# A change to a kernel

A Trainium2 kernel in raw Bass. Each change is traced through the code before it is run; then its result is given, and at the end why.

## The inputs

From the reference program:

~~~python
D_MODEL = 1024
BATCH = 1
SEQ = 512
DEPTH = 1
GRID_W = 64
N_MEM = 256
HEAD_DIM = 64
MIX_WIDTH = D_MODEL
POOL_WIDTH = MIX_WIDTH // 4
POOL_WINDOWS = (2, 4, 8, 16)
POOL_GROUP = POOL_WIDTH // len(POOL_WINDOWS)
MLSTM_WIDTH = MIX_WIDTH // 4
MLSTM_HEADS = MLSTM_WIDTH // HEAD_DIM
MLSTM_CHUNK = 128
MLSTM_CONV = 5
ATTN_Q_WIDTH = MIX_WIDTH // 2
ATTN_Q_HEADS = ATTN_Q_WIDTH // HEAD_DIM
ATTN_KV_HEADS = ATTN_Q_HEADS // 4
ATTN_KV_WIDTH = ATTN_KV_HEADS * HEAD_DIM
Q_BLOCK = 128
ROPE_THETA = 10000.0
IN_SPLITS = (POOL_WIDTH, MLSTM_WIDTH, MLSTM_WIDTH, MLSTM_WIDTH, MLSTM_WIDTH,
             2 * MLSTM_HEADS, 2 * MLSTM_HEADS, ATTN_Q_WIDTH, ATTN_KV_WIDTH, ATTN_KV_WIDTH)
IN_COLS = sum(IN_SPLITS)
CA_HEADS = 4
CA_WIDTH = D_MODEL // 2
CA_HEAD_DIM = CA_WIDTH // CA_HEADS
N_EXPERTS = 16
EC_CAPACITY_FACTOR = 2
D_FF_EXPERT = 2 * D_MODEL
EPS = 1e-6
F32 = jnp.float32
CTX_LEN = 256
MLA_HEADS = 8
MLA_NOPE = 64
MLA_ROPE = 32
MLA_V = 64
Q_LORA = 256
KV_LORA = 128
def setup_inputs(seed=0):
    out = dict(first_inputs(seed))
    for name, value in second_inputs(seed + 1).items():
        if name != "x":
            out[name + "_2"] = value
    return out
def setup_inputs(seed=0):
    import zlib
    import numpy as np
    out = dict(_drawn_inputs(seed))
    spreads = {}
    factors = {'mlstm_norm_g': 3.433,
     'q_norm_g': 8.0,
     'k_norm_g': 8.0,
     'norm_mem_g': 5.406,
     'ctx_2': 5.752,
     'b_mod_2': 8.0,
     'norm_g_2': 8.0,
     'g_cq_2': 8.0,
     'w_uq_2': 5.453,
     'g_ckv_2': 8.0,
     'rpb_2': 55.545}
    for name, (base, spread) in spreads.items():
        noise = np.random.default_rng([zlib.crc32(name.encode()), seed]).standard_normal(out[name].shape)
        drawn = base * np.exp(spread * noise) if base else spread * noise
        out[name] = jnp.asarray(drawn.astype(out[name].dtype))
    for name, factor in factors.items():
        out[name] = (out[name] * factor).astype(out[name].dtype)
    return out
~~~

## The kernel

This version passes the check below. Parts that the changes do not touch are left out, as marked.

~~~python
import math
from contextlib import ExitStack
import numpy as np
import concourse.bass as bass
from concourse import mybir
F32 = mybir.dt.float32
F32R = mybir.dt.float32r
ACT = mybir.ActivationFunctionType
ALU = mybir.AluOpType
AX = mybir.AxisListType.X
P = 128
D = 1024
KD = D // P
S = 512
T = S // P
N_MEM = 256
HD = 64
GRID_W = 64
# ... lines 19 to 33 left out
CTX = 256
NTOK = S + CTX
KT2 = NTOK // P
MLA_H, NOPE, ROPE = 8, 64, 32
QK_MLA = NOPE + ROPE
Q_LORA, KV_LORA = 256, 128
NA_H, NA_KR, NA_KC = 8, 8, 16
ROPE_THETA = 10000.0
BANK = 512
NBANK = 8
SLOT = 4096
# ... lines 45 to 60 left out
    row, col = (tok // GRID_W).astype(np.float32), (tok % GRID_W).astype(np.float32)
# ... lines 62 to 79 left out
        self.psum = psum
# ... lines 81 to 83 left out
        self.next = 0
    def take(self, n):
        return [self.take_at(None) for _ in range(n)]
    def take_at(self, bank):
        if bank is None:
            bank = self.next
            self.next = (bank + 1) % NBANK
        g = self.used[bank] * NBANK + bank
        self.used[bank] += 1
        return g
    def last(self, bank):
        return (self.used[bank] - 1) * NBANK + bank
    def at(self, g):
        return self.psum[:, g % NBANK, :]
    def acquire(self, pe, g):
        if g >= NBANK:
            pe.wait_ge(self.free_sem[g % NBANK], g // NBANK)
    def filled(self, ins, g):
        ins.then_inc(self.full_sem[g % NBANK], 1)
    def full(self, eng, g):
        eng.wait_ge(self.full_sem[g % NBANK], g // NBANK + 1)
    def release(self, ins, g):
        ins.then_inc(self.free_sem[g % NBANK], 1)
    def drained(self, eng, g):
        eng.wait_ge(self.free_sem[g % NBANK], g // NBANK + 1)
def build(nc, a, out):
    ctx = ExitStack()
    pe, act, dve, pool, sp = nc.tensor, nc.scalar, nc.vector, nc.gpsimd, nc.sync
    with ctx:
        sems = {}
        def sem(name):
            if name not in sems:
                sems[name] = ctx.enter_context(nc.semaphore(name))
            return sems[name]
        def sb(name, cols, parts=P):
            return ctx.enter_context(nc.sbuf_tensor(name, [parts, cols], F32))
        psum = ctx.enter_context(nc.psum_tensor("psum", [P, NBANK, BANK], F32))
        B = Banks(nc, ctx, psum)
# ... lines 122 to 125 left out
        W = sb("work_area", 10304)
        extra = sb("extra", SLOT)
# ... lines 128 to 144 left out
        def cut(base, o, *dims, parts=P):
            n = int(np.prod(dims))
            v = base[0:parts, o:o + n]
            if len(dims) == 2:
                v = v.rearrange("p (a b) -> p a b", a=dims[0])
            if len(dims) == 3:
                v = v.rearrange("p (a b c) -> p a b c", a=dims[0], b=dims[1])
            return v
        def slot(s):
            return ring[:, s * SLOT:(s + 1) * SLOT]
        ident = const[:, C_ID:C_ID + P]
        ones = const[:, C_ONE:C_ONE + P]
# ... lines 157 to 162 left out
        columns = sm(n_rows)
# ... lines 164 to 168 left out
        g_cq_col, g_ckv_col = column["g_cq_2"], column["g_ckv_2"]
# ... lines 170 to 182 left out
        def link(ins):
            n_dve[0] += 1
            ins.then_inc(dve_step, 1)
            dve.wait_ge(dve_step, n_dve[0])
        pool_step = sem("pool_step")
        n_pool = [0]
        def pool_link(ins):
            n_pool[0] += 1
            ins.then_inc(pool_step, 1)
            pool.wait_ge(pool_step, n_pool[0])
# ... lines 193 to 220 left out
        rows = W[0:n_rows, 2048:2048 + P]
# ... lines 222 to 287 left out
        oaT = cut(slot(6), 0, 4, S)
        kn_hi = rounded("kn_hi", 6 * SLOT + 2048, MLA_H // 2, NTOK)
        kn_lo = rounded("kn_lo", 6 * SLOT + 2048 + MLA_H // 2 * NTOK, MLA_H // 2, NTOK)
        kr_parts = rounded("kr_parts", 3072, NTOK, base=extra_at)
        qn_hi, qn_lo = rounded("qn_hi", 0, MLA_H // 2, S, base=hn_at), rounded("qn_lo", 2048, MLA_H // 2, S, base=hn_at)
        qr_parts = rounded("qr_parts", 5 * SLOT, MLA_H, S)
        kr_copies = hn_flat[:, 3072:3072 + KT2 * 3 * ROPE].rearrange("p (t i c) -> p t i c", t=KT2, i=3)
        q_rope = cut(hn_flat, 2048, T, MLA_H, ROPE)
        q_copies = slot(2)[:, 0:T * MLA_H * 3 * ROPE].rearrange("p (t h i c) -> p t h i c", t=T, h=MLA_H, i=3)
        ckv = cut(extra, 2048, KT2, KV_LORA + ROPE)
        va = cut(W, 0, KT2, MLA_H * HD)
        ckvT = W[:, 3072:3840]
        uq = cut(W, 4096, 2, MLA_H * QK_MLA)
        ukv = cut(W, 5632, MLA_H, NOPE + HD)
# ... lines 302 to 309 stand in the diff
        kbT = cut(ring, 6 * SLOT + 2048, 4, S)
        vb = cut(ring, 6 * SLOT + 5120, T, NA_H * HD)
        na_table = W[:, na_at:na_zero].rearrange("p (e h c) -> p e h c", e=2, h=NA_H)
        pt_na = [cut(slot(5), i * 2048, T, S) for i in range(2)]
# ... lines 314 to 330 left out
        def by_rows(v, lo=0, hi=GRID_H):
# ... lines 332 to 334 left out
        def copy(eng, o, i, scale=None, bias=None):
            if eng is act:
                kw = {}
                if scale is not None:
                    kw["scale"] = scale
                if bias is not None:
                    kw["bias"] = bias
                return act.activation(o, i, ACT.Identity, **kw)
            if scale is None and bias is None:
                return dve.tensor_copy(o, i)
            if scale is None:
                return dve.tensor_scalar(o, i, bias, None, ALU.add)
            if bias is None:
                return dve.tensor_scalar(o, i, scale, None, ALU.mult)
            return dve.tensor_scalar(o, i, scale, bias, ALU.mult, ALU.add)
# ... lines 350 to 353 left out
        def rms_rows(src, dst, tiles, width, mark):
# ... lines 355 to 358 left out
            turn, rows = norms
# ... lines 360 to 365 left out
            def on_dve():
                dve.wait_ge(squared, rows)
                dve.tensor_scalar(ms, ss, 1.0 / width, EPS, ALU.mult, ALU.add).then_inc(mean_ready, 1)
# ... lines 369 to 373 left out
        def add_norm(groups, src, dst, mark, arrived=None):
# ... lines 375 to 400 left out
        def three_passes(g, o, w, x, weights_move=False):
            pairs = []
            for k in range(w[0].shape[1]):
                (wh, wl), (xh, xl) = ([half[:, k, :] for half in v] for v in (w, x))
                for a_, b_ in ((wh, xh), (wh, xl), (wl, xh)):
                    pairs.append((b_, a_) if weights_move else (a_, b_))
            B.filled(product(g, o, pairs), g)
        def turn_tiles(groups, src, mark, tiles=range(T)):
# ... lines 409 to 415 left out
        def drain_tiles(eng, groups, dst, scale, bias=None):
# ... lines 417 to 424 left out
        def product(g, o, pairs):
            for i, (l, r) in enumerate(pairs):
                ins = pe.matmul(o, l, r, start=(i == 0), stop=(i == len(pairs) - 1))
            return ins
# ... lines 429 to 437 left out
        def drain_rows(eng, groups, tiles, dst, scale=None, bias=None):
# ... lines 439 to 448 left out
        def drain(eng, g, o, i, scale=None, bias=None):
# ... lines 450 to 452 left out
        def plan_attention(heads, step):
            nj = len(heads[0])
            quarter = T // nj
            units = [(c, part * quarter + q, j) for c in range(len(heads)) for part in range(nj)
                     for q in range(quarter) for j in range(nj)]
            n, order, turned, n_out = len(units), [], 0, 0
            for i in range(0, n + step * LAG, step):
                order += [("S", u) for u in range(i, min(i + step, n))]
                while turned < min(i + step - LAG, n) or (i + step >= n + step * LAG and turned < n):
                    order.append(("T", turned))
                    turned += 1
                while (n_out + 1) * T + O_LATER <= turned or (turned == n and n_out < n // T):
# ... lines 465 to 480 stand in the diff
                return flat[:, o:o + width]
            def turn_at(m):
                return psum[:, TURN_BANKS[m % len(TURN_BANKS)], 0:per_turn * P]
# ... lines 484 to 493 stand in the diff
            def taken_by(e, m):
                return base[e] + sum(turner(i) is e for i in range(m + 1))
            base = dict(turns_before)
            turns_before[pe] += n_pieces
# ... lines 498 to 505 left out
            entry = [B.last(b) for b in range(OUT_BANK)]
            g_out = [B.take_at(OUT_BANK) for n in range(len(units) // T)]
            if outs is not None:
# ... lines 509 to 527 stand in the diff
                        pe.wait_ge(taken[e], taken_by(e, m - len(TURN_BANKS)))
                    for k in range(per_turn):
                        ins = pe.transpose(turn_at(m)[:, k * P:(k + 1) * P],
                                           weights_from(pbuf[u % np_], m % banks_each * per_turn + k), ident)
                    ins.then_inc(turned, 1)
            def out_pe(n):
                g, c = g_out[n], units[n * T][0]
                B.acquire(pe, g)
                if late:
                    pe.wait_ge(sem("at_recip"), recips_done + n + 1)
                    for u in range(T):
                        q, j = u // nj, u % nj
                        pe.matmul(B.at(g)[j * dv:(j + 1) * dv, cols + q * P:cols + (q + 1) * P],
                                  group_recip(n)[:, u:u + 1].to_broadcast([P, dv]), ident, start=True, stop=True,
                                  skip_group_check=True)
                for e in set(turners):
                    pe.wait_ge(taken[e], taken_by(e, (n + 1) * T * banks_each - 1))
                pieces = [v_at(heads[c][j], units[n * T][1]) for j in range(nj)]
# ... lines 546 to 562 left out
            def take_turns(eng, u):
                n, q, j = u // T, u % T // nj, u % nj
                for m in range(banks_each):
                    piece = u * banks_each + m
                    if turner(piece) is eng:
                        if n >= len(ptbuf):
                            B.full(eng, g_out[n - len(ptbuf)])
                        eng.wait_ge(turned, base[pe] + piece + 1)
                        dst = turns_at(n)[:, j, m * per_turn:(m + 1) * per_turn, q * P:(q + 1) * P]
                        copy(eng, dst, turn_at(piece).rearrange("p (k q) -> p k q", k=per_turn)).then_inc(taken[eng], 1)
# ... lines 573 to 579 stand in the diff
                                act.wait_ge(turned, base[pe] + (i - np_ + 1) * banks_each)
                            act.activation(p, score_at(i), ACT.Exp, bias=neg_max(i), accum_out=sums(i)).then_inc(exped, 1)
                        else:
                            act.activation(p, p, ACT.Exp, scale=-1.0, bias=neg_max(i), accum_out=sums(i)).then_inc(exped, 1)
                        if (act, i) in besides:
                            besides[act, i]()
                    elif kind == "T":
# ... lines 587 to 603 stand in the diff
                            if i >= np_:
                                dve.wait_ge(turned, base[pe] + (i - np_ + 1) * banks_each)
                            v, kinds = bias(heads[c][j], qt)
                            dve.tensor_tensor_reduce(
                                out=kinds(pbuf[i % np_]), in0=kinds(score_at(i)), in1=v, scale=-1.0, scalar=-2 * NEG,
                                op0=ALU.add, op1=ALU.min, accum_out=neg_max(i)).then_inc(maxed, 1)
# ... lines 610 to 620 left out
                    else:
                        c, qt, _ = units[i * T]
# ... lines 623 to 631 left out
            def at(lo, hi):
                return lambda score: score[:, lo:hi]
            return lambda h, qt: [(at(lo, hi), k(h)) for lo, hi, k in parts]
        def values_at(v, n, cols):
            return lambda h, qt: [(v(h, k), k, 0, cols) for k in range(n)]
        def scaled_out(dst, whole):
            def out(c, q, r, o, g):
                v = dst(c, q)
                if len(v.shape) > 2:
                    r, o = rows_of(r), rows_of(o)
                link(dve.tensor_tensor(v, r, v, ALU.mult) if whole else dve.tensor_copy(v, r))
                B.release(dve.tensor_tensor(v, o, v, ALU.mult), g)
            return out
# ... lines 645 to 1550 left out
        HOME = (0, 1, 2, 0, 1, 0, 1, 0, 1, 0)
# ... lines 1552 to 1567 left out
        PART = dict(lora=0, za=1, kb=5, qb=9, zb=13, vb=17, g=21)
        w_rounded, w_split = sem("w_rounded"), sem("w_split")
        def round_part(i, used=None):
            b, c, n, high = parts[i]
            act.wait_ge(block_loaded[HOME[b]], loads_until(b))
            if used is not None:
                B.full(act, used)
            act.activation(high[:], block_view(b)[:, :, c:c + n], ACT.Identity).then_inc(w_rounded, 1)
        def rest_of_parts(lo, hi):
            for i in range(lo, hi):
                b, c, n, high = parts[i]
                pool.wait_ge(w_rounded, i + 1)
                pool.tensor_tensor(block_lo(b)[:, :, c:c + n], block_view(b)[:, :, c:c + n],
                                   high[:].bitcast(F32), ALU.subtract).then_inc(w_split, 1)
# ... lines 1582 to 1586 left out
        def load_blocks(lo, hi):
            for b in range(lo, hi):
                before = [i for i in range(b) if HOME[i] == HOME[b]]
# ... lines 1590 to 1648 left out
        def two_norms_dve():
# ... lines 1650 to 1659 left out
            dve.tensor_scalar(means2[:, T:], means2[:, T:], 1.0 / D, EPS, ALU.mult, ALU.add).then_inc(sem("x_means"), 1)
# ... lines 1661 to 1671 left out
        h2_rounded, h2_split = sem("h2_rounded"), sem("h2_split")
        def x2_split(eng):
            tile = lambda v, t: v[:, :, t * P:(t + 1) * P]
            for t in range(T + 1):
                if t < T:
                    drain_tiles(eng, g_x2[2 * t:2 * t + 2], tile(h2T, t), mod[:, KD:, 0], mod[:, 0:KD, 0])
                    if eng is act:
                        for g in g_x2[2 * t:2 * t + 2]:
                            B.drained(act, g)
                        act.activation(tile(h2_hi, t), tile(h2T, t), ACT.Identity).then_inc(h2_rounded, 1)
                        if t == 1:
                            round_part(PART["za"])
                if eng is dve and t >= 1:
                    dve.wait_ge(h2_rounded, t)
                    dve.tensor_tensor(tile(h2_lo, t - 1), tile(h2T, t - 1), tile(h2_hi, t - 1).bitcast(F32),
                                      ALU.subtract).then_inc(h2_split, 1)
        h2 = (h2_hi, h2_lo)
# ... lines 1689 to 1695 stand in the diff
            for t, g in enumerate(g_lora):
# ... lines 1697 to 1708 stand in the diff
            for c in range(1, 4):
                round_part(PART["za"] + c)
            for t, g in enumerate(g_lora):
                B.full(act, g)
                act.activation(cq[:, t, :], B.at(g)[:, N_CKV:N_LORA], ACT.Identity)
                B.release(copy(act, ckv[:, t, :], B.at(g)[:, 0:N_CKV]), g)
            for g in g_lora:
                B.drained(act, g)
# ... lines 1717 to 1722 stand in the diff
            x1, x2 = v[:, :, :, 0, :], v[:, :, :, 1, :]
            n = v.shape[1]
# ... lines 1725 to 1732 left out
        def mla_in_dve():
            norm_kv_dve()
            kr = ckv[:, 0:T, KV_LORA:].rearrange("p t (a x f) -> p t a x f", a=2, x=2)
# ... lines 1736 to 1772 stand in the diff
                for t in (2 * i, 2 * i + 1):
                    ins = product(g, B.at(g)[:, t % 2 * 256:t % 2 * 256 + 256].rearrange("p (h c) -> p h c", h=MLA_H),
# ... lines 1775 to 1780 stand in the diff
                for j in range(2):
# ... lines 1782 to 1799 stand in the diff
                for t in range(T):
# ... lines 1801 to 1883 stand in the diff
                half, t = i // T, i % T
                for n in (2 * half, 2 * half + 1):
                    part(PART["vb"] + n)
                high = part_hi[:, 2 - 2 * half:4 - 2 * half].rearrange("p q k c -> p k q c")
                low = block_lo(BLOCK["vb"])[:, :, 256 * half:256 * (half + 1)].rearrange("p k (q c) -> p k q c", q=2)
# ... lines 1889 to 1897 stand in the diff
                    round_part(PART["qb"] + c, g)
            for c, g in enumerate(g_qb):
                if (g % 2 == 0) == (eng is act):
# ... lines 1901 to 1918 left out
        def na_keys(h, qt):
            keys = lambda t: kbT[odd(h), h // 2, t * P:(t + 1) * P]
# ... lines 1921 to 1935 left out
        na_pe, na_act, na_dve, g_na_end = attention(
            pairs2, S, lambda h, qt: qbT[odd(h), h // 2, SHIFT + qt * P:SHIFT + (qt + 1) * P], na_keys, na_values, HD, p_na, pt_na,
            scaled_out(lambda i, q: obT[:, i, SHIFT + q.start:SHIFT + q.stop], True), step=2, bias=na_bias,
            besides={(act, 24): lambda: round_part(PART["g"])})
        def na_table_dve():
            B.drained(dve, g_mla_end)
# ... lines 1942 to 1952 left out
        out_parts = [(oaT, oa_hi[:], oa_lo[:], None, g_na_end), (obT[:, :, 0:S], ob_hi[:], ob_lo[:][:, :, 0:S], (sem("ob_wrapped"), 1), g_na_end)]
        OUT_A, OUT_B, OUT_W = {}, {}, {}
        def wab_part(i, w, w_lo, landed, groups, name):
            index = (OUT_A, OUT_B)[name == "b"]
# ... lines 1957 to 2189 left out
        def na_cells():
            B.drained(sp, g_columns[0])
            sp.wait_ge(sem("na_filled"), 16)
            for r in range(GRID_H):
                rows = rpb_turned[:].rearrange("c (h r) -> c h r", h=NA_H)[:, :, NA_KR - 1 - r:2 * NA_KR - 1 - r]
                sp.dma_start(na_dram[0, r, :, 15:31, :].rearrange("h c r -> c h r"), rows[7:23]).then_inc(sem("na_cells"), 16)
                sp.dma_start(na_dram[1, r, :, 8:39, :].rearrange("h c r -> c h r"), rows).then_inc(sem("na_cells"), 16)
        N_CELLS = 2 * GRID_H
        def second_loads():
# ... lines 2199 to 2206 left out
            sp.dma_start(uq, a["w_uq_2"][0].rearrange("(k p) c -> p k c", p=P)).then_inc(sem("up_in"), 16)
            sp.dma_start(ukv, a["w_ukv_2"][0].rearrange("p (h c) -> p h c", h=MLA_H)).then_inc(sem("up_in"), 16)
# ... lines 2209 to 2211 left out
            for w in range(NA_KC):
                first = NA_KC - 1 - w
# ... lines 2214 to 2229 left out
        def _(_):
# ... lines 2231 to 2238 left out
        def _(_):
# ... lines 2240 to 2254 left out
            mlstm_norm_pool()
            rest_of_ymix(4, 5, 6, 2, 3, 7)
            ca_wo_pool()
# ... lines 2258 to 2264 stand in the diff
            rest_of_parts(PART["g"] + 12, len(parts))
            rest_of_out_parts(2, len(out_parts))
        @block.tensor
        def _(_):
# ... lines 2269 to 2286 left out
            route_pe()
            experts_pe()
            turn2_pe()
# ... lines 2290 to 2296 stand in the diff
            na_pe()
            y_pe()
        @block.scalar
        def _(_):
# ... lines 2301 to 2348 left out
        def _(_):
# ... lines 2350 to 2406 left out
~~~

## The check

Each version is built for the chip and then run in the instruction-level simulator with its race detector on. The run must end, and the outputs must be finite and agree with the reference within bounds. A version can fail by a data race, a semaphore race, a deadlock, NaN or inf, wrong values, a read of memory that it has not written, or a refusal by the build. The simulator fills memory that was never written with NaN and refuses most reads of bytes that still belong to an earlier tile. The race detector takes semaphore waits and drains, with what follows from them, as order. Queue order serves between TensorE's matmuls and transposes, except in the row-tile case below; on another engine it does not order a compute instruction's write after an earlier compute instruction's read, whatever the distance. It also counts as data races, when nothing orders them, two engines on one PSUM bank and 32-partition quadrant, reads included; two matmuls from different row tiles of one tiling mode into one bank and quadrant; and two Pool instructions in which different Q7 cores both read or both write the same 16 partitions, the cores being counted from each operand's start partition. A wait on an engine's compute instruction covers its earlier compute instructions. Most reads of SBUF or PSUM bytes last written under another tensor's name are refused, padding included.

## Change 1, to the kernel above

~~~diff
--- before.py
+++ after.py
@@ -302,8 +302,10 @@
         cq = cut(W, 6656, T, Q_LORA)
         cqT = cut(W, 7680, 2, S)
         rope2_t = [cut(W, 8704 + i * 128, MLA_H, 2, 8) for i in range(2)]
-        pt_mla = [cut(W, 3072, KT2, S), cut(slot(2), 0, KT2, S)]
-        p_mla = [W[:, 6144 + i * NTOK:6144 + (i + 1) * NTOK] for i in range(4)]
+        N_PT = 4
+        pt_mla = [cut(W, 3072 + i * 2 * S, 2, S) for i in range(N_PT)]
+        pt_sums = [cut(W, 3072 + (N_PT + i) * 2 * S, 2, S) for i in range(2)]
+        recip_mla, max_mla = extra[:, 2048:2048 + S], cut(extra, 2048 + S, T, 2 * ROPE)
         na_at, na_zero = 2048, 6144
         qbT = cut(W, 6400, 4, QB)
         obT = cut(hn_flat, 0, 4, QB)
@@ -465,16 +467,15 @@
                     order.append(("O", n_out))
                     n_out += 1
             return nj, units, order
-        units_before, turns_before = [0, 0], {act: 0, dve: 0, pe: 0}
+        units_before, turns_before = {"scored": 0, "exped": 0, "maxed": 0, "recips": 0}, {act: 0, dve: 0, pe: 0}
         at_recip = sm(8)
         def attention(heads, width, q_at, k_at, v_at, dv, pbuf, ptbuf, o_out, step=1, late=True, turners=(act, dve), bias=None,
-                      turned_from=None, besides={}, outs=None, passes=None):
+                      turned_from=None, besides={}, outs=None):
             nkt, np_ = width // P, len(pbuf)
             nj, units, order = plan_attention(heads, step)
             cols = S // nj
             flat = psum[:].rearrange("p b c -> p (b c)")
             banks_each = -(-width // BANK)
-            score_passes = passes or (lambda h, qt: [(at, [(q_at(h, qt), keys)]) for at, keys in k_at(h, qt)])
             n_scores, per_turn = SCORE_BANKS // banks_each, nkt // banks_each
             def score_at(u):
                 o = (u % n_scores) * banks_each * BANK
@@ -484,10 +485,11 @@
             scored, exped, maxed, normed = sem("at_scores"), sem("at_exp"), sem("at_max"), sem("at_weights")
             turned = sem("at_turned")
             taken = {act: sem("at_taken_act"), dve: sem("at_taken_dve")}
-            before = units_before[0]
-            recips_done = units_before[1] // T
-            units_before[0] += len(units)
-            units_before[1] += len(units) if late else 0
+            scored_before, exped_before, maxed_before = (units_before[n] for n in ("scored", "exped", "maxed"))
+            recips_done = units_before["recips"]
+            for name in ("scored", "exped", "maxed"):
+                units_before[name] += len(units)
+            units_before["recips"] += len(units) // T if late else 0
             n_pieces = len(units) * banks_each
             weights_from = turned_from or (lambda p, k: p[:, k * P:(k + 1) * P])
             turner = lambda m: turners[m % len(turners)]
@@ -509,19 +511,18 @@
                 outs += g_out
             B.next = 0
             def scores_pe(first):
-                pieces = [score_passes(heads[units[u][0]][units[u][2]], units[u][1]) for u in range(first, first + step)]
-                for s, (_, sides) in enumerate(pieces[0]):
-                    for m in range(len(sides)):
-                        for u in range(first, first + step):
-                            if s == 0 and m == 0 and u >= n_scores:
-                                pe.wait_ge(exped, before + u - n_scores + 1)
-                            at, sides = pieces[u - first][s]
-                            queries, keys = sides[m]
-                            ins = pe.matmul(at(score_at(u)), queries, keys, start=(m == 0), stop=(m == len(sides) - 1))
-                            if s == len(pieces[0]) - 1 and m == len(sides) - 1:
-                                ins.then_inc(scored, 1)
+                pieces = [k_at(heads[units[u][0]][units[u][2]], units[u][1]) for u in range(first, first + step)]
+                for s in range(len(pieces[0])):
+                    for u in range(first, first + step):
+                        c, qt, j = units[u]
+                        if s == 0 and u >= n_scores:
+                            pe.wait_ge(exped, exped_before + u - n_scores + 1)
+                        at, keys = pieces[u - first][s]
+                        ins = pe.matmul(at(score_at(u)), q_at(heads[c][j], qt), keys, start=True, stop=True)
+                        if s == len(pieces[0]) - 1:
+                            ins.then_inc(scored, 1)
             def turn_pe(u):
-                pe.wait_ge(*((exped, before + u + 1) if late else (normed, u + 1)))
+                pe.wait_ge(*((exped, exped_before + u + 1) if late else (normed, u + 1)))
                 for m in range(u * banks_each, (u + 1) * banks_each):
                     if m >= len(TURN_BANKS):
                         e = turner(m - len(TURN_BANKS))
@@ -573,7 +574,7 @@
             def on_act():
                 for kind, i in order:
                     if kind == "S":
-                        act.wait_ge(maxed, before + i + 1)
+                        act.wait_ge(maxed, maxed_before + i + 1)
                         p = pbuf[i % np_]
                         if bias is None:
                             if i >= np_:
@@ -587,17 +588,17 @@
                         take_turns(act, i)
             def on_dve():
                 def divide(i):
-                    dve.wait_ge(exped, before + i + 1)
+                    dve.wait_ge(exped, exped_before + i + 1)
                     r = group_recip(i // T)[:, i % T:i % T + 1]
                     link(dve.reciprocal(r, sums(i)))
                     dve.tensor_scalar(pbuf[i % np_], pbuf[i % np_], r, None, ALU.mult).then_inc(normed, 1)
                 def recips(n):
-                    dve.wait_ge(exped, before + (n + 1) * T)
+                    dve.wait_ge(exped, exped_before + (n + 1) * T)
                     dve.reciprocal(group_recip(n), group_sums(n)).then_inc(sem("at_recip"), 1)
                 for kind, i in order:
                     if kind == "S":
                         c, qt, j = units[i]
-                        dve.wait_ge(scored, before + i + 1)
+                        dve.wait_ge(scored, scored_before + i + 1)
                         if bias is None:
                             dve.tensor_reduce(neg_max(i), score_at(i), AX, ALU.max, negate=True).then_inc(maxed, 1)
                         else:
@@ -1689,7 +1690,9 @@
         def tokens(t):
             return [v[:, :, t * P:(t + 1) * P] for v in h2]
         g_lora = B.take(T)
-        g_za = B.take(4)
+        g_za = B.take(3)
+        g_cqT = B.take(2)
+        g_za += B.take(1)
         last_of_block.update({BLOCK["lora"]: g_lora[-1], BLOCK["za"]: g_za[-1]})
         def mla_in_pe():
             w = part(PART["lora"])
@@ -1697,12 +1700,19 @@
                 pe.wait_ge(h2_split, t + 1)
                 B.acquire(pe, g)
                 three_passes(g, B.at(g)[:, 0:N_LORA], w, tokens(t), weights_move=True)
-            channels_pe("za", g_za)
-        def channels_pe(name, groups):
-            for c, g in enumerate(groups):
+            channels_pe("za", g_za, range(3))
+            pe.wait_ge(sem("cq_n"), T)
+            for c, g in enumerate(g_cqT):
+                B.acquire(pe, g)
+                for t in range(T):
+                    ins = pe.transpose(B.at(g)[:, t * P:(t + 1) * P], cq[:, t, c * P:(c + 1) * P], ident)
+                B.filled(ins, g)
+            channels_pe("za", g_za, (3,))
+        def channels_pe(name, groups, chunks=range(4)):
+            for c in chunks:
                 w = part(PART[name] + c)
-                B.acquire(pe, g)
-                three_passes(g, B.at(g), w, h2)
+                B.acquire(pe, groups[c])
+                three_passes(groups[c], B.at(groups[c]), w, h2)
         norm_kv_act, norm_kv_dve = rms_rows(ckv[:, :, 0:KV_LORA], ckv[:, :, 0:KV_LORA], KT2, KV_LORA, sem("ckv_n"))
         norm_q_act, norm_q_dve = rms_rows(cq, cq, T, Q_LORA, sem("cq_n"))
         def mla_in_act():
@@ -1717,6 +1727,10 @@
             norm_kv_act(junk=cut(hn_flat, 1024, KT2, KV_LORA))
             norm_q_act(junk=cut(hn_flat, 2048, T, Q_LORA))
             for c, g in enumerate(g_za):
+                if c == 3:
+                    for i, gt in enumerate(g_cqT):
+                        B.full(act, gt)
+                        B.release(copy(act, cqT[:, i, :], B.at(gt), g_cq_col[:, i:i + 1]), gt)
                 B.full(act, g)
                 B.release(act.activation(oaT[:, c, :], B.at(g), ACT.Silu), g)
         def rotate_halves(v, cos, sin, done=None):
@@ -1736,37 +1750,23 @@
             link(rotate_halves(kr, cos2, sin2))
             dve.tensor_copy(kr_copies, ckv[:, :, KV_LORA:].unsqueeze(2).to_broadcast([P, KT2, 3, ROPE])).then_inc(sem("kr"), 1)
             norm_q_dve()
+        B.next = 3
+        g_qr = B.take(2)
         g_ckvT = B.take(2)
         g_krT = B.take(2)
-        g_cqT = B.take(2)
-        g_qr = B.take(2)
+        g_va = B.take(KT2)
         g_kn = B.take(MLA_H)
-        g_va = B.take(KT2)
-        g_qn = B.take(MLA_H // 2)
+        g_qn = B.take(1)
         g_qrT = B.take(MLA_H)
         KEY_SEGS = ((0, S), (S, NTOK))
+        MLA_PAIRS, N_TILES = MLA_H // 2, MLA_H // 2 * KT2
+        ROWS_BANK = 3
+        before_maxima, before_rows = [B.last(b) for b in range(3)], B.last(ROWS_BANK)
+        g_qn += [B.take_at(b) for b in (4, 5, 6)]
+        before_scores = [B.last(b) for b in (4, 5)]
         def mla_up_pe():
-            pe.wait_ge(sem("ckv_n"), KT2)
-            pe.wait_ge(sem("kr"), 1)
-            for i, g in enumerate(g_ckvT):
-                B.acquire(pe, g)
-                for t in range(T * i, min(T * i + T, KT2)):
-                    ins = pe.transpose(B.at(g)[:, (t % T) * P:(t % T + 1) * P], ckv[:, t, 0:KV_LORA], ident)
-                B.filled(ins, g)
-            for i, g in enumerate(g_krT):
-                B.acquire(pe, g)
-                for t in range(T * i, min(T * i + T, KT2)):
-                    ins = pe.transpose(B.at(g)[0:3 * ROPE, (t % T) * P:(t % T + 1) * P],
-                                       kr_copies[:, t].rearrange("p i c -> p (i c)"), ident)
-                B.filled(ins, g)
-            pe.wait_ge(sem("cq_n"), T)
-            for c, g in enumerate(g_cqT):
-                B.acquire(pe, g)
-                for t in range(T):
-                    ins = pe.transpose(B.at(g)[:, t * P:(t + 1) * P], cq[:, t, c * P:(c + 1) * P], ident)
-                B.filled(ins, g)
             pe.wait_ge(sem("up_in"), 16 * 2)
-            for g in (*g_ckvT, *g_cqT):
+            for g in g_cqT:
                 B.drained(pe, g)
             for i, g in enumerate(g_qr):
                 B.acquire(pe, g)
@@ -1775,6 +1775,25 @@
                                   [(cqT[:, c, t * P:(t + 1) * P], uq[:, c, :].rearrange("p (h c) -> p h c", h=MLA_H)[:, :, NOPE:])
                                    for c in range(2)])
                 B.filled(ins, g)
+            pe.wait_ge(sem("ckv_n"), KT2)
+            for i, g in enumerate(g_ckvT):
+                B.acquire(pe, g)
+                for t in range(T * i, min(T * i + T, KT2)):
+                    ins = pe.transpose(B.at(g)[:, (t % T) * P:(t % T + 1) * P], ckv[:, t, 0:KV_LORA], ident)
+                B.filled(ins, g)
+            pe.wait_ge(sem("kr"), 1)
+            for i, g in enumerate(g_krT):
+                B.acquire(pe, g)
+                for t in range(T * i, min(T * i + T, KT2)):
+                    ins = pe.transpose(B.at(g)[0:3 * ROPE, (t % T) * P:(t % T + 1) * P],
+                                       kr_copies[:, t].rearrange("p i c -> p (i c)"), ident)
+                B.filled(ins, g)
+            for g in g_ckvT:
+                B.drained(pe, g)
+            for t, g in enumerate(g_va):
+                B.acquire(pe, g)
+                B.filled(product(g, B.at(g).rearrange("p (h d) -> p h d", h=MLA_H),
+                                 [(ckvT[:, t * P:(t + 1) * P], ukv[:, :, NOPE:])]), g)
             for i, g in enumerate(g_kn):
                 (lo, hi) = KEY_SEGS[i % 2]
                 B.acquire(pe, g)
@@ -1782,18 +1801,7 @@
                     ins = pe.matmul(B.at(g)[j * NOPE:(j + 1) * NOPE, 0:hi - lo], ukv[:, i // 2 * 2 + j, 0:NOPE], ckvT[:, lo:hi],
                                     start=True, stop=True, skip_group_check=True)
                 B.filled(ins, g)
-            for t, g in enumerate(g_va):
-                B.acquire(pe, g)
-                B.filled(product(g, B.at(g).rearrange("p (h d) -> p h d", h=MLA_H),
-                                 [(ckvT[:, t * P:(t + 1) * P], ukv[:, :, NOPE:])]), g)
-            for i, g in enumerate(g_qn):
-                B.acquire(pe, g)
-                for c in range(2):
-                    for j in range(2):
-                        h = 2 * i + j
-                        ins = pe.matmul(B.at(g)[j * NOPE:(j + 1) * NOPE, :], uq[:, c, h * QK_MLA:h * QK_MLA + NOPE], cqT[:, c, :],
-                                        start=(c == 0), stop=(c == 1), skip_group_check=True)
-                B.filled(ins, g)
+            mla_queries_pe(0)
             pe.wait_ge(sem("q_rot"), T)
             for h, g in enumerate(g_qrT):
                 B.acquire(pe, g)
@@ -1801,83 +1809,261 @@
                     ins = pe.transpose(B.at(g)[0:3 * ROPE, t * P:(t + 1) * P],
                                        q_copies[:, t, h].rearrange("p i c -> p (i c)"), ident)
                 B.filled(ins, g)
-        KR, KN, QN, QR = T, T + 2, T + 2 + MLA_H, T + 2 + MLA_H + MLA_H // 2
+        def mla_queries_pe(i):
+            g = g_qn[i]
+            B.acquire(pe, g)
+            for c in range(2):
+                for j in range(2):
+                    h = 2 * i + j
+                    ins = pe.matmul(B.at(g)[j * NOPE:(j + 1) * NOPE, :], uq[:, c, h * QK_MLA:h * QK_MLA + NOPE], cqT[:, c, :],
+                                    start=(c == 0), stop=(c == 1), skip_group_check=True)
+            B.filled(ins, g)
+        KR, KN, QN, QR = T, T + 2, T + 2 + MLA_H, T + 3 + MLA_H
+        QN_ROUNDED = [QN + 1] + [QR + MLA_H + i for i in (1, 2, 3)]
         def kn_of(v, i):
             lo, hi = KEY_SEGS[i % 2]
             return v[:, i // 2, lo:hi]
         def mla_up_act():
+            for i, g in enumerate(g_qr):
+                B.full(act, g)
+                B.release(copy(act, q_rope[:, 2 * i:2 * i + 2].rearrange("p t h c -> p (t h c)"), B.at(g)), g)
             for g, (lo, hi) in zip(g_ckvT, KEY_SEGS):
                 B.full(act, g)
                 B.release(copy(act, ckvT[:, lo:hi], B.at(g)[:, 0:hi - lo], g_ckv_col), g)
+            act.activation(kr_parts[3 * ROPE:3 * ROPE + 1, :], ones[3 * ROPE:3 * ROPE + 1, 0:1].to_broadcast([1, NTOK]), ACT.Identity)
             for g, (lo, hi) in zip(g_krT, KEY_SEGS):
                 B.full(act, g)
                 act.activation(kr_parts[0:3 * ROPE, lo:hi], B.at(g)[0:3 * ROPE, 0:hi - lo], ACT.Identity).then_inc(h2_rounded, 1)
-            for c, g in enumerate(g_cqT):
+            for t, g in enumerate(g_va):
                 B.full(act, g)
-                B.release(copy(act, cqT[:, c, :], B.at(g), g_cq_col[:, c:c + 1]), g)
-            for i, g in enumerate(g_qr):
-                B.full(act, g)
-                B.release(copy(act, q_rope[:, 2 * i:2 * i + 2].rearrange("p t h c -> p (t h c)"), B.at(g)), g)
+                B.release(copy(act, va[:, t, :], B.at(g)), g)
             for i, g in enumerate(g_kn):
                 B.full(act, g)
                 v = kn_of(kn_hi, i)
                 act.activation(v, B.at(g)[:, 0:v.shape[1]], ACT.Identity).then_inc(h2_rounded, 1)
-            for t, g in enumerate(g_va):
-                B.full(act, g)
-                B.release(copy(act, va[:, t, :], B.at(g)), g)
-            for i, g in enumerate(g_qn):
-                B.full(act, g)
-                act.activation(qn_hi[:, i, :], B.at(g), ACT.Identity).then_inc(h2_rounded, 1)
+            mla_queries_act(0)
             for h, g in enumerate(g_qrT):
                 B.full(act, g)
                 act.activation(qr_parts[0:3 * ROPE, h, :], B.at(g)[0:3 * ROPE, :], ACT.Identity).then_inc(h2_rounded, 1)
+            for i in range(1, MLA_PAIRS):
+                mla_queries_act(i)
+        def mla_queries_act(i):
+            B.full(act, g_qn[i])
+            act.activation(qn_hi[:, i, :], B.at(g_qn[i]), ACT.Identity).then_inc(h2_rounded, 1)
         def mla_up_dve():
-            lo_rows = slice(ROPE, 2 * ROPE)
-            for i, (g, (lo, hi)) in enumerate(zip(g_krT, KEY_SEGS)):
-                dve.wait_ge(h2_rounded, KR + i + 1)
-                v = kr_parts[lo_rows, lo:hi]
-                B.release(dve.tensor_tensor(v, B.at(g)[lo_rows, 0:hi - lo], v.bitcast(F32), ALU.subtract), g)
             for t in range(T):
                 B.drained(dve, g_qr[t // 2])
                 v = q_rope[:, t].rearrange("p h (a x f) -> p h a x f", a=2, x=2)
                 c, s = (r[:, t].unsqueeze(1).to_broadcast([P, MLA_H, 2, 8]) for r in (cos2, sin2))
                 link(rotate_halves(v, c, s))
                 dve.tensor_copy(q_copies[:, t], q_rope[:, t].unsqueeze(2).to_broadcast([P, MLA_H, 3, ROPE])).then_inc(sem("q_rot"), 1)
+            lo_rows = slice(ROPE, 2 * ROPE)
+            for i, (g, (lo, hi)) in enumerate(zip(g_krT, KEY_SEGS)):
+                dve.wait_ge(h2_rounded, KR + i + 1)
+                v = kr_parts[lo_rows, lo:hi]
+                B.release(dve.tensor_tensor(v, B.at(g)[lo_rows, 0:hi - lo], v.bitcast(F32), ALU.subtract), g)
+            dve.memset(max_mla, 0.0)
             for i, g in enumerate(g_kn):
                 dve.wait_ge(h2_rounded, KN + i + 1)
                 v, high = kn_of(kn_lo, i), kn_of(kn_hi, i)
                 B.release(dve.tensor_tensor(v, B.at(g)[:, 0:v.shape[1]], high.bitcast(F32), ALU.subtract), g)
-            for i, g in enumerate(g_qn):
-                dve.wait_ge(h2_rounded, QN + i + 1)
-                B.release(dve.tensor_tensor(qn_lo[:, i, :], B.at(g), qn_hi[:, i, :].bitcast(F32), ALU.subtract), g)
+            mla_queries_dve(0)
             lo_rows = slice(2 * ROPE, 3 * ROPE)
             for h, g in enumerate(g_qrT):
                 dve.wait_ge(h2_rounded, QR + h + 1)
                 v = qr_parts[lo_rows, h, :]
                 B.release(dve.tensor_tensor(v, B.at(g)[lo_rows, :], v.bitcast(F32), ALU.subtract), g)
-        def mla_ready_pe():
-            for g in (*g_krT, *g_kn, *g_qn, *g_qrT):
-                B.drained(pe, g)
+        def mla_queries_dve(i):
+            dve.wait_ge(h2_rounded, QN_ROUNDED[i])
+            B.release(dve.tensor_tensor(qn_lo[:, i, :], B.at(g_qn[i]), qn_hi[:, i, :].bitcast(F32), ALU.subtract), g_qn[i])
         pairs2 = [(2 * i, 2 * i + 1) for i in range(4)]
-        def mla_passes(h, qt):
-            i, rows, q = h // 2, slice(h % 2 * NOPE, h % 2 * NOPE + NOPE), slice(qt * P, (qt + 1) * P)
-            qh, ql, qr = qn_hi[rows, i, q], qn_lo[rows, i, q], qr_parts[0:3 * ROPE, h, q]
-            def segment(lo, hi):
-                kh, kl = kn_hi[rows, i, lo:hi], kn_lo[rows, i, lo:hi]
-                return (lambda score: score[:, lo:hi]), [(qh, kh), (qh, kl), (ql, kh), (qr, kr_parts[0:3 * ROPE, lo:hi])]
-            return [segment(lo, hi) for lo, hi in KEY_SEGS]
-        mla_pe, mla_act, mla_dve, g_mla_end = attention(
-            pairs2, NTOK, None, None,
-            values_at(lambda h, kt: va[:, kt, h * HD:(h + 1) * HD], KT2, 2 * P), HD, p_mla, pt_mla,
-            scaled_out(lambda i, q: oaT[:, i, q], True),
-            step=2, besides={(act, 24): lambda: round_part(PART["kb"])}, passes=mla_passes)
-        g_kb = B.take(4)
-        g_qb = B.take(4)
+        g_oa = [B.take_at(6 + c % 2) for c in range(MLA_PAIRS)]
+        g_mla_end = g_oa[-1]
+        flat_psum = psum[:].rearrange("p b c -> p (b c)")
+        rough_at = lambda j: flat_psum[:, j * NTOK:(j + 1) * NTOK]
+        ROUGH_SEGS = (((0, 512), (512, NTOK)), ((256, NTOK), (0, 256)))
+        scored, exped, maxed, turned = sem("at_scores"), sem("at_exp"), sem("at_max"), sem("at_turned")
+        max_rows_taken, recips_ready = sem("at_taken_act"), sem("at_recip")
+        scored0, exped0, maxed0, recips0 = (units_before[n] for n in ("scored", "exped", "maxed", "recips"))
+        turned0, taken0 = turns_before[pe], turns_before[act]
+        units_before["scored"] += MLA_PAIRS * (T + KT2)
+        units_before["exped"] += N_TILES
+        units_before["maxed"] += MLA_PAIRS * T
+        units_before["recips"] += MLA_PAIRS
+        turns_before[pe] += MLA_PAIRS
+        turns_before[act] += MLA_PAIRS
+        scores_in_order = [("rough", 0, qt) for qt in range(T)]
+        for c in range(MLA_PAIRS):
+            for kt in range(KT2):
+                scores_in_order.append(("exact", c, kt))
+                if kt < T and c + 1 < MLA_PAIRS:
+                    scores_in_order.append(("rough", c + 1, kt))
+        scored_at = {what: scored0 + n + 1 for n, what in enumerate(scores_in_order)}
+        rows_of_head = lambda j: slice(j * NOPE, (j + 1) * NOPE)
+        POOL_STEPS = 5
+        def summed_at(i):
+            c, kt = i // KT2, i % KT2
+            return POOL_STEPS + c * (KT2 - 1) + max(kt, 1)
+        def score_pair(i):
+            return 0 if i > 3 * KT2 and i % 2 == 1 else 4
+        def score_bank(i, j):
+            return psum[:, score_pair(i) + j, :]
+        def rough_scores_pe(c, qt):
+            q = slice(qt * P, (qt + 1) * P)
+            if (c, qt) == (0, 0):
+                for g in (*before_maxima, *g_krT, *g_kn, g_qn[0], *g_qrT):
+                    B.drained(pe, g)
+            else:
+                pe.wait_ge(maxed, maxed0 + c * T + qt)
+            if (c, qt) == (1, 0):
+                for g in g_qn[1:]:
+                    B.drained(pe, g)
+            for j in range(2):
+                (lo, hi), r = ROUGH_SEGS[j][0], rows_of_head(j)
+                pe.matmul(rough_at(j)[:, lo:hi], qn_hi[r, c, q], kn_hi[r, c, lo:hi], start=True, stop=False)
+            for j in range(2):
+                (lo, hi), r = ROUGH_SEGS[j][1], rows_of_head(j)
+                pe.matmul(rough_at(j)[:, lo:hi], qn_hi[r, c, q], kn_hi[r, c, lo:hi], start=True, stop=False)
+                pe.matmul(rough_at(j)[:, lo:hi], qr_parts[0:3 * ROPE, 2 * c + j, q], kr_parts[0:3 * ROPE, lo:hi],
+                          start=False, stop=True)
+            for j in range(2):
+                lo, hi = ROUGH_SEGS[j][0]
+                ins = pe.matmul(rough_at(j)[:, lo:hi], qr_parts[0:3 * ROPE, 2 * c + j, q], kr_parts[0:3 * ROPE, lo:hi],
+                                start=False, stop=True)
+            ins.then_inc(scored, 1)
+        def maxima_turn_pe(c):
+            pe.wait_ge(maxed, maxed0 + (c + 1) * T)
+            if c == 0:
+                B.drained(pe, before_rows)
+            if c >= 3:
+                pe.wait_ge(recips_ready, recips0 + c - 2)
+            for qt in range(T):
+                ins = pe.transpose(psum[0:2 * ROPE, ROWS_BANK, qt * P:(qt + 1) * P], max_mla[:, qt, :], ident)
+            ins.then_inc(turned, 1)
+        def exact_scores_pe(i):
+            c, kt = i // KT2, i % KT2
+            keys = slice(kt * P, (kt + 1) * P)
+            if i == 0:
+                for g in before_scores:
+                    B.drained(pe, g)
+            elif i < 3 * KT2 + 1:
+                pe.wait_ge(exped, exped0 + i)
+            else:
+                pe.wait_ge(exped, exped0 + i - 1)
+            if kt == 0:
+                pe.wait_ge(max_rows_taken, taken0 + c + 1)
+            for n, (k, q) in enumerate(((kn_hi, qn_hi), (kn_lo, qn_hi), (kn_hi, qn_lo))):
+                for j in range(2):
+                    r = rows_of_head(j)
+                    pe.matmul(score_bank(i, j), k[r, c, keys], q[r, c, :], start=(n == 0), stop=False)
+            for j in range(2):
+                ins = pe.matmul(score_bank(i, j), kr_parts[0:3 * ROPE + 1, keys], qr_parts[0:3 * ROPE + 1, 2 * c + j, :],
+                                start=False, stop=True)
+            ins.then_inc(scored, 1)
+        def mla_values_pe(i):
+            c, kt = i // KT2, i % KT2
+            g = g_oa[c]
+            if i == 0:
+                for gv in g_va:
+                    B.drained(pe, gv)
+            if kt == 0:
+                B.acquire(pe, g)
+            pe.wait_ge(exped, exped0 + i + 1)
+            for j in range(2):
+                h = 2 * c + j
+                pe.matmul(B.at(g)[rows_of_head(j), :], va[:, kt, h * HD:(h + 1) * HD], pt_mla[i % N_PT][:, j, :],
+                          start=(kt == 0), stop=(kt == KT2 - 1), skip_group_check=True)
+        def mla_sums_pe(c):
+            pe.wait_ge(sem("pool_step"), summed_at(c * KT2 + KT2 - 1))
+            pe.wait_ge(max_rows_taken, taken0 + min(c + 3, MLA_PAIRS))
+            for j in range(2):
+                ins = pe.matmul(psum[rows_of_head(j), ROWS_BANK, :], ones[:, 0:HD], pt_sums[c % 2][:, j, :],
+                                start=True, stop=True, skip_group_check=True)
+            B.filled(ins, g_oa[c])
+        def mla_pe():
+            for qt in range(T - 1):
+                rough_scores_pe(0, qt)
+                if qt < T - 2:
+                    mla_queries_pe(qt + 1)
+            rough_scores_pe(0, T - 1)
+            mla_queries_pe(MLA_PAIRS - 1)
+            maxima_turn_pe(0)
+            for i in range(N_TILES):
+                c, kt = i // KT2, i % KT2
+                exact_scores_pe(i)
+                if i >= 1:
+                    mla_values_pe(i - 1)
+                if kt < T and c + 1 < MLA_PAIRS:
+                    rough_scores_pe(c + 1, kt)
+                if kt == T and c + 1 < MLA_PAIRS:
+                    maxima_turn_pe(c + 1)
+                if kt == KT2 - 1 and c >= 1:
+                    mla_sums_pe(c - 1)
+            mla_values_pe(N_TILES - 1)
+        def max_rows_act(c):
+            act.wait_ge(turned, turned0 + c + 1)
+            for j in range(2):
+                row = 3 * ROPE
+                ins = act.activation(qr_parts[row:row + 1, 2 * c + j, :], psum[j * ROPE:j * ROPE + 1, ROWS_BANK, :],
+                                     ACT.Identity)
+            ins.then_inc(max_rows_taken, 1)
+        def mla_act():
+            max_rows_act(0)
+            for i in range(N_TILES):
+                c, kt = i // KT2, i % KT2
+                act.wait_ge(scored, scored_at["exact", c, kt])
+                if i >= N_PT:
+                    act.wait_ge(sem("pool_step"), summed_at(i - N_PT))
+                first = score_pair(i)
+                act.activation(pt_mla[i % N_PT], psum[:, first:first + 2, :], ACT.Exp).then_inc(exped, 1)
+                if kt == T and c + 1 < MLA_PAIRS:
+                    max_rows_act(c + 1)
+                if i in (2, 7, 12, 14):
+                    round_part(PART["kb"] + (2, 7, 12, 14).index(i))
+        def rough_maxima_dve(c, qt):
+            dve.wait_ge(scored, scored_at["rough", c, qt])
+            v = flat_psum[:, 0:2 * NTOK].rearrange("p (j k) -> p j k", j=2)
+            dve.tensor_reduce(max_mla[:, qt, 0::ROPE], v, AX, ALU.max, negate=True).then_inc(maxed, 1)
+        def mla_out_dve(c):
+            g = g_oa[c]
+            B.full(dve, g)
+            ins = dve.reciprocal(recip_mla, psum[:, ROWS_BANK, :])
+            ins.then_inc(recips_ready, 1)
+            dve.wait_ge(recips_ready, recips0 + c + 1)
+            link(dve.tensor_tensor(oaT[:, c, :], oaT[:, c, :], recip_mla, ALU.mult))
+            B.release(dve.tensor_tensor(oaT[:, c, :], B.at(g), oaT[:, c, :], ALU.mult), g)
+        def mla_dve():
+            for qt in range(T):
+                rough_maxima_dve(0, qt)
+                if qt > 0:
+                    mla_queries_dve(qt)
+            for c in range(MLA_PAIRS):
+                if c + 1 < MLA_PAIRS:
+                    for qt in range(T):
+                        rough_maxima_dve(c + 1, qt)
+                if c >= 1:
+                    mla_out_dve(c - 1)
+            mla_out_dve(MLA_PAIRS - 1)
+        def mla_sums_pool(c):
+            total = pt_sums[c % 2]
+            if c >= 2:
+                B.full(pool, g_oa[c - 2])
+            for kt in range(1, KT2):
+                i = c * KT2 + kt
+                pool.wait_ge(exped, exped0 + i + 1)
+                before = pt_mla[(i - 1) % N_PT] if kt == 1 else total
+                pool_link(pool.tensor_tensor(total, before, pt_mla[i % N_PT], ALU.add))
+        g_kb = [B.take_at(b) for b in (4, 5, 6, 1)]
+        g_qb = [B.take_at(b) for b in (0, 7, 2, 3)]
+        B.next = 4
         g_zb = B.take(4)
         g_vb = B.take(2 * T)
         last_of_block.update({BLOCK["kb"]: g_kb[-1], BLOCK["vb"]: g_vb[-1], BLOCK["qb"]: g_qb[-1], BLOCK["zb"]: g_zb[-1]})
         def na_in_pe():
-            channels_pe("kb", g_kb)
+            channels_pe("kb", g_kb, (0,))
+            mla_sums_pe(MLA_PAIRS - 1)
+            channels_pe("kb", g_kb, (1, 2, 3))
+            pe.wait_ge(recips_ready, recips0 + MLA_PAIRS)
             channels_pe("qb", g_qb)
             channels_pe("zb", g_zb)
             for i, g in enumerate(g_vb):
@@ -1889,9 +2075,6 @@
                 B.acquire(pe, g)
                 three_passes(g, B.at(g)[:, 0:256].rearrange("p (q c) -> p q c", q=2), (high, low), tokens(t), weights_move=True)
         def na_in_drain(eng):
-            if eng is act:
-                for c in range(1, 4):
-                    round_part(PART["kb"] + c, g_mla_end)
             for c, g in enumerate(g_kb):
                 drain(eng, g, kbT[:, c, :], B.at(g))
                 if eng is act:
@@ -2258,7 +2441,11 @@
             two_norms_pool()
             B.full(pool, g_ckvc)
             rest_of_parts(0, 1)
-            rest_of_parts(1, PART["g"] + 8)
+            rest_of_parts(1, PART["kb"])
+            for c in range(MLA_PAIRS):
+                mla_sums_pool(c)
+                rest_of_parts(PART["kb"] + c, PART["kb"] + c + 1)
+            rest_of_parts(PART["qb"], PART["g"] + 8)
             rest_of_out_parts(0, 1)
             rest_of_parts(PART["g"] + 8, PART["g"] + 12)
             rest_of_out_parts(1, 2)
@@ -2290,7 +2477,6 @@
             key_pair_ctx_pe(1)
             mla_in_pe()
             mla_up_pe()
-            mla_ready_pe()
             mla_pe()
             na_in_pe()
             na_ready_pe()
~~~

### Trace

1. Inventory, in diff order.
 - Buffers: `pt_mla` becomes four [P,2,512] tiles at W 3072..7168, `pt_sums` two at 7168..9216. `recip_mla` is extra 2048..2560 and `max_mla` is extra 2560..2816.
 - `attention`: counters split by name, `passes` dropped.
 - `g_lora/g_za/g_cqT`: the cq transposes move between za chunks 2 and 3.
 - `mla_up_*`: reordered, `g_qn[1..3]` deferred to banks 4, 5, 6, ones written to row 96 of `kr_parts`.
 - New MLA: rough maxima in banks 0-2, max rows and later row sums in bank 3, exact scores in banks 4/5 or 0/1, outputs in banks 6/7, Pool partial sums.
 - `g_kb`, `g_qb` get explicit banks. `na_in_pe` places the last sums after kb chunk 0. `mla_ready_pe` goes and Pool parts are split.

2. Does the up-projection count `h2_rounded` correctly? ACT increments twice for krT (5, 6), eight times for kn (7..14), once for qn[0] (15), eight times for qrT (16..23), then 24, 25, 26. DVE waits for KR+i+1 = 5, 6; KN+i+1 = 7..14; `QN_ROUNDED` = [15, 24, 25, 26]; QR+h+1 = 16..23. All agree.

3. Does `max_mla` overwrite ckv bytes still to be read? DVE's memset follows its wait for h2_rounded 6, which ACT raises after `B.full` of the second krT. The ckvT transposes and the `kr` wait precede that on PE, so every reader of ckv is covered. `kr_parts` begins at extra 3072, beyond 2816.

4. Do the new `pt_mla` tiles destroy uq or ckvT early? The last uq and cqT reads are in `mla_queries_pe(3)`, issued before `maxima_turn_pe(0)` and every exact score. ACT's Exp waits for an exact `scored` value, and a wait on a PE instruction covers its earlier ones. Pool's writes at 7168 wait for `exped`. Closed.

5. Removed `mla_ready_pe`: rough (0,0) drains banks 0-2, krT, kn, qn[0] and qrT. Rough (1,0) drains `g_qn[1:]`. Exact 0 drains the last groups of banks 4 and 5, which are qn[1] and qn[2]. `maxima_turn_pe(0)` drains bank 3. `mla_values_pe(0)` drains va. All removed waits have successors.

6. Rough score bank layout: head 0 fills flat 0..512 and 512..768, head 1 fills 1024..1536 and 768..1024. In shared bank 1, head 0's group is closed by its K=96 product before head 1's start, so no open sum is cleared. The two 64-row products there are separated by that K=96 product, which is another tiling mode. DVE reads only after `scored`, and the next rough waits for `maxed`.

7. Exact banks: i=0..18 use 4/5, with wait exped i. i=19 uses 0/1, whose last rough readers are covered by `maxed0 + 16` in `maxima_turn_pe(3)`. i=20 waits for exped 19, which is the reader of i=18. i=21 waits for exped 20, which is the reader of i=19. i=23 waits for 22. Closed.

8. Row 96 of `qr_parts`: ACT writes it from PSUM rows 0 and 32, and exact tile kt=0 of pair c waits for taken c+1. The `kr_parts` ones row is written by ACT before its krT increments, so the krT drain covers it. The output of `tensor_reduce` at columns 0 and 32 is transposed to exactly those PSUM rows.

9. Pool counts: each pair makes five links. `summed_at(0)` = 5+0+1 = 6, `summed_at(5)` = 10, `summed_at(23)` = 5+15+5 = 25. The base of 5 depends on left-out Pool code. Pool overwrites `pt_sums[c%2]` for c=2 after full `g_oa[0]`, hence after PE read it. Closed.

10. Bank 3 is written by turns and sums on PE, and read by ACT (max rows) and DVE (`reciprocal(recip_mla, psum[:, ROWS_BANK, :])`). Against ACT: sums 0 at c=1, kt=5 waits for taken 3, turns 0..2 being issued. Sums 1 waits for 4. Turn 2 follows exact 6, which waited for taken 2. ACT is ordered.

11. Bank 3 against DVE: turn 3 waits for recips 1, so reciprocal 0 has finished before it and before sums 1. What orders sums 2 after reciprocal 1? At i=19 PE runs `mla_values_pe(18)`, whose `B.acquire` of `g_oa[3]` in bank 7 needs the release of `g_oa[1]`. DVE does that in `mla_out_dve(1)` after reciprocal 1. Sums 2 comes at i=23, so this closes.

12. What orders sums 3 after reciprocal 2? After sums 2, PE runs `mla_values_pe(22)` before it at i=23, then `mla_values_pe(23)`, which waits for exped 24 on ACT. Next is `channels_pe("kb", g_kb, (0,))`, then `mla_sums_pe(3)`. Chunk 0 acquires `g_kb[0]` in bank 4, whose previous group is qn[1], released by `mla_queries_dve(1)` long before. So that acquire gives nothing about reciprocal 2.

13. Other routes: sums 3 waits for pool_step 25 and for max_rows_taken 4. Pool's pair 3 waits for `exped` and `B.full(pool, g_oa[1])`; that full is raised by sums 1 on PE and says nothing of reciprocal 2. kb part 0 comes through ACT's `round_part` at i=2 and Pool's subtraction, with no DVE step in the printed lines. ACT's Exp waits for `scored` and `pool_step`. The inside of `part` is left out; its printed producers carry `w_split`.

14. The waits that would cover reciprocal 2 stand later: `g_kb[2]` in bank 6 needs the release of `g_oa[2]`, and `pe.wait_ge(recips_ready, recips0 + MLA_PAIRS)` follows all kb chunks. Both come after sums 3. Thus DVE's read of bank 3 in `mla_out_dve(2)` and PE's start=True write of bank 3 in sums 3 are unordered, in all four quadrants. The Trainium skill's PSUM page states that such a pair, TensorE write and VectorE read in one bank and quadrant, must be guarded by semaphore.

15. Could distance in time hide it? Kb chunk 0 is 24 matmuls of 512 columns, so reciprocal 2 usually finishes earlier and values may be right. Between two engines the detector counts only waits and drains, and what follows from them.

16. Remaining handover: kb banks 5 and 1 follow exped 24. Bank 7 is acquired after `g_oa[3]`'s release, bank 3 after recips 4. `mla_out_dve` waits for its own reciprocal through `recips_ready` before reading `recip_mla`. No cycle appears: sums 3 needs only Pool and ACT, and DVE output 3 needs sums 3.

17. Weighing: counts, buffers and values trace through. The one open pair is reciprocal 2 against sums 3 in bank 3, missing on every schedule as an ordering. The forecast is a data race, with the unseen inside of `part` the only reserve.

Verdict before the run: it fails with a data race (chance of passing: 14 in 100).

### Result

The version failed with a data race.

~~~text
PsumBankConflict: PSUM bank conflict (core 0): PE WRITE(psum) and the earlier PE WRITE(psum) both use PSUM bank 1, partitions 0-31, and nothing orders them: the earlier instruction is PE instruction #4112 and engine PE is only synchronized with PE instructions through #4109. PSUM collision: two Tensor Engine matmuls from different row tiles (stationary operands at SBUF partitions 0 and 64, tiling mode 64x128) write the same PSUM bank quadrant (partitions 0-127 and 0-127) without ordering. The PE array runs different row tiles of one tiling mode concurrently; on trn2 this is NRT error 1004 (PSUM_COLLISION) at 4 or more fp32 columns per matmul and silently wrong sums at 1-2 columns.
Prior Instruction I-3740 :  PE Matmult out=[dt.float32@psum_set+512:[[4096, 128], [1, 256]]] in=[dt.float32r@kn_hi_72_set+512:[[3072, 64], [1, 256]], dt.float32r@qn_hi_75_set:[[2048, 64], [1, 128]]] start_tensor_calc=True stop_tensor_calc=False tile_size=(64, 128) tile_position=(0, 0) 
Current Instruction I-3742 :  PE Matmult out=[dt.float32@psum_set+768:[[4096, 128], [1, 256]]] in=[dt.float32r@kn_hi_72_set+196608:[[3072, 64], [1, 256]], dt.float32r@qn_hi_75_set+131072:[[2048, 64], [1, 128]]] start_tensor_calc=True stop_tensor_calc=False tile_size=(64, 128) tile_position=(64, 0) 
~~~

## Trying a fix

The message names two `kn_hi` matmuls, I-3740 and I-3742, mode 64x128. The first writes 512..768 of PSUM from partition 0, the second 768..1024 from partition 64. Both lie in bank 1. They come from the second loop of `rough_scores_pe`: `ROUGH_SEGS` puts head 0's tail and head 1's front there. Step 6 saw both and took the K=96 product between them as separation, but it waits for nothing, so PE is synchronized only through #4109 while the earlier write is #4112. Head 1 must wait for a completion at or after head 0's write. Head 0's closing product can count on `scored`, which PE already raises, so no semaphore is added. Bank 3 also lacks an order, found in steps 12 to 14: `mla_sums_pe(3)` against reciprocal 2. `mla_sums_pe` gains that wait.

~~~diff
--- before.py
+++ after.py
@@ -1887,5 +1887,5 @@
         scored0, exped0, maxed0, recips0 = (units_before[n] for n in ("scored", "exped", "maxed", "recips"))
         turned0, taken0 = turns_before[pe], turns_before[act]
-        units_before["scored"] += MLA_PAIRS * (T + KT2)
+        units_before["scored"] += MLA_PAIRS * (2 * T + KT2)
         units_before["exped"] += N_TILES
         units_before["maxed"] += MLA_PAIRS * T
@@ -1893,10 +1893,10 @@
         turns_before[pe] += MLA_PAIRS
         turns_before[act] += MLA_PAIRS
-        scores_in_order = [("rough", 0, qt) for qt in range(T)]
+        scores_in_order = [(kind, 0, qt) for qt in range(T) for kind in ("closed", "rough")]
         for c in range(MLA_PAIRS):
             for kt in range(KT2):
                 scores_in_order.append(("exact", c, kt))
                 if kt < T and c + 1 < MLA_PAIRS:
-                    scores_in_order.append(("rough", c + 1, kt))
+                    scores_in_order += [("closed", c + 1, kt), ("rough", c + 1, kt)]
         scored_at = {what: scored0 + n + 1 for n, what in enumerate(scores_in_order)}
         rows_of_head = lambda j: slice(j * NOPE, (j + 1) * NOPE)
@@ -1925,6 +1925,9 @@
                 (lo, hi), r = ROUGH_SEGS[j][1], rows_of_head(j)
                 pe.matmul(rough_at(j)[:, lo:hi], qn_hi[r, c, q], kn_hi[r, c, lo:hi], start=True, stop=False)
-                pe.matmul(rough_at(j)[:, lo:hi], qr_parts[0:3 * ROPE, 2 * c + j, q], kr_parts[0:3 * ROPE, lo:hi],
-                          start=False, stop=True)
+                ins = pe.matmul(rough_at(j)[:, lo:hi], qr_parts[0:3 * ROPE, 2 * c + j, q], kr_parts[0:3 * ROPE, lo:hi],
+                                start=False, stop=True)
+                if j == 0:
+                    ins.then_inc(scored, 1)
+                    pe.wait_ge(scored, scored_at["closed", c, qt])
             for j in range(2):
                 lo, hi = ROUGH_SEGS[j][0]
@@ -1977,4 +1980,5 @@
             pe.wait_ge(sem("pool_step"), summed_at(c * KT2 + KT2 - 1))
             pe.wait_ge(max_rows_taken, taken0 + min(c + 3, MLA_PAIRS))
+            pe.wait_ge(recips_ready, recips0 + c)
             for j in range(2):
                 ins = pe.matmul(psum[rows_of_head(j), ROWS_BANK, :], ones[:, 0:HD], pt_sums[c % 2][:, j, :],
~~~

Each rough tile now raises `scored` twice, first at head 0's close. The list `scores_in_order` keeps PE's issue order, so every `scored_at` value moves with it, and the total becomes 4 * (8 + 6) = 56 for the next attention. PE's wait needs only its own earlier product. `recips0 + c` asks for reciprocal c-1, which needs only sums c-1: no cycle. What remains is left-out code: the Pool base of 5, the buffers behind `round_part`, and faults the early stop hid. Chance of passing: 66 in 100.

The patched version passed the check.

The pass confirms the cause. Counting head 0's closing product on `scored` and waiting for it cures the bank 1 fault; the patched version was not run on a chip. The bank 3 wait was not tested alone, and for sums 0 to 2 printed waits already cover it. "needs only sums c-1" is false: `mla_out_dve(c - 1)` also follows pair c+1's rough maxima, which come before sums c, so no cycle.

## Why change 1 failed

The rule is in the check: queue order does not serve between different row tiles of one tiling mode in one bank and quadrant. Before the change `score_at(u)` gave each unit whole banks, `banks_each * BANK` apart, reused only behind `exped`. The PSUM page of the Trainium skill measured error 1004 or wrong sums for such overlapping writes. Whether the K=96 product keeps them apart on a chip was not run.

The trace in hindsight. The forecast was right, but by a different cause. Step 6 closed the reported pair falsely with "The two 64-row products there are separated by that K=96 product, which is another tiling mode". Step 17 is false in "The one open pair is reciprocal 2 against sums 3 in bank 3": the bank 1 pair is open too, and is met first.

Steps 12 to 14 decided the forecast. Their pair is likely a second fault on the printed lines, with the inside of `part` left out, and no message reports it. The patched version adds a wait for it together with the bank 1 cure, so its pass does not settle whether the failing version had that fault. Step 9's base of 5 also rested on left-out Pool code.

To carry over. When a change places the outputs of matmuls from different row tiles of one tiling mode, such as operands that start at partitions 0 and 64, compute the bank and quadrant of each output. Two that share both need a wait for the earlier one's completion or an explicit drain between them, even where their columns are disjoint. Do not count a matmul of another tiling mode between them as order.
